# A change to a kernel

A Trainium2 kernel in Tile. Each change is traced through the code before it is run; then its result is given, and at the end why.

## The inputs

From the reference program:

~~~python
D_MODEL = 1024
BATCH = 1
SEQ = 512
DEPTH = 2
CHUNK = 64
N_A_LAYERS = DEPTH // 2
N_B_LAYERS = DEPTH - N_A_LAYERS
A_WIDTH = 2 * D_MODEL
A_GROUP_LEN = 128
A_HEAD_CH = 128
A_HEADS = A_WIDTH // A_HEAD_CH
B_HEAD_DIM = 64
B_HEADS = D_MODEL // B_HEAD_DIM
B_WIDTH = B_HEADS * B_HEAD_DIM
B_PREV_CHUNKS = 8
B_BAND = (B_PREV_CHUNKS + 1) * CHUNK
B_LEFT_PAD = B_PREV_CHUNKS * CHUNK
REL_CLIP = 256
N_REL = 2 * REL_CLIP + 1
EPS = 1e-6
NEG_INF = -1e30
DEPTH_2 = 1
HG_HEADS = 8
HG_DIM = 128
HG_WIDTH = HG_HEADS * HG_DIM
HG_CHUNK = 32
MLA_HEADS = 8
QK_NOPE = 128
QK_ROPE = 64
QK_DIM = QK_NOPE + QK_ROPE
V_DIM = 128
Q_LORA = 3 * D_MODEL // 8
KV_LORA = D_MODEL // 4
MLA_WIDTH = MLA_HEADS * V_DIM
Q_BLOCK = 128
ROPE_THETA = 10000.0
N_BRANCH = 2
IN_SPLITS = (HG_WIDTH, HG_WIDTH, HG_WIDTH, HG_WIDTH,
             Q_LORA, KV_LORA, QK_ROPE, MLA_WIDTH,
             N_BRANCH * D_MODEL)
IN_COLS = sum(IN_SPLITS)
_drawn_inputs = setup_inputs
def setup_inputs(seed=0):
    out = dict(first_inputs(seed))
    for name, value in second_inputs(seed + 1).items():
        if name != "x":
            out[name + "_2"] = value
    return out
def setup_inputs(seed=0):
    import zlib
    import numpy as np
    out = dict(_drawn_inputs(seed))
    spreads = {}
    factors = {'a_norm_g': 3.305,
     'a_ln_g': 8.0,
     'a_ln_b': 8.0,
     'kv_norm_g': 8.0,
     'b_norm_g': 8.0,
     'final_norm_g': 2.71,
     'norm_g_2': 5.962,
     'b_gate_2': 8.0,
     'lb_logits_2': 8.0,
     'hg_norm_g_2': 28.646,
     'q_a_g_2': 8.0,
     'kv_a_g_2': 8.0,
     'final_norm_g_2': 7.745}
    for name, (base, spread) in spreads.items():
        noise = np.random.default_rng([zlib.crc32(name.encode()), seed]).standard_normal(out[name].shape)
        drawn = base * np.exp(spread * noise) if base else spread * noise
        out[name] = __import__('jax').numpy.asarray(drawn.astype(out[name].dtype))
    for name, factor in factors.items():
        out[name] = (out[name] * factor).astype(out[name].dtype)
    return out
~~~

## The kernel

This version passes the check below. Parts that the changes do not touch are left out, as marked.

~~~python
from contextlib import ExitStack
import concourse.bass as bass
import concourse.tile as tile
from concourse import mybir
from concourse._compat import with_exitstack
F32 = mybir.dt.float32
F32R = mybir.dt.float32r
U32 = mybir.dt.uint32
ACTF = mybir.ActivationFunctionType
ALU = mybir.AluOpType
AX = mybir.AxisListType
S = 512
D = 1024
EPS = 1e-6
NEG = -1e30
GAIN_COLS = {"a": 0, "kv": 8, "b": 16, "f": 24, "n2": 32, "f2": 40, "bg": 48, "lb": 64, "hg": 80, "qa": 81, "kva": 84}
N_GAIN = 86
HANK = 639
FILL = [("cq", 0), ("cq", 1), ("cq", 2), ("ckv", 0), ("ckv", 1), ("kr", 0), ("g0", 0), ("g0", 1)]
def chunk_order():
    o = []
    o += [("av", g, j) for g in range(4) for j in range(4)]
    for h in range(9):
        o += [("au", h), ("az", h)]
    o += [("ao", 0, m) for m in range(8)]
    for h in range(9, 16):
        o += [("au", h), ("az", h)]
    o += [("ao", 1, m) for m in range(8)]
    o += [("bv", g, j) for g in range(2) for j in range(4)]
    o += [("bk", m) for m in range(8)]
    o += [("bq", g, j) for g in range(2) for j in range(4)]
    o += [("bz", m) for m in range(8)]
    o += [("bo", m) for m in range(8)]
    o += [("hi", g, j) for g in range(2) for j in range(4)]
    o += [("hz", g, j) for g in range(2) for j in range(4)]
    for h in range(8):
        o += [("hf", h), ("hq", h), FILL[h]]
    o += [("g0", m) for m in range(2, 8)]
    o += [("pa", m) for m in range(4)]
    o += [("vm", 0), ("vm", 1), ("qr", 0), ("qr", 1)]
    o += [("pa", m) for m in range(4, 8)]
    o += [("kn", 0), ("qn", 0), ("mz", 0), ("qn", 1), ("mz", 1), ("mz", 2)]
    o += [("kn", 1), ("qn", 2), ("mz", 3), ("mz", 4), ("qn", 3), ("mz", 5), ("mz", 6), ("mz", 7)]
    o += [("g1", m) for m in range(4)]
    for m in range(4):
        o += [("pb", m), ("g1", m + 4)]
    o += [("pb", m) for m in range(4, 8)]
    o += [("wo", g, j) for g in range(2) for j in range(4)]
    return o
ORDER = chunk_order()
WIDTH = {"qn": 768, "qr": 768}
@with_exitstack
def kernel_body(ctx: ExitStack, tc: tile.TileContext, wall, x_t, gains, ln_gb, ws_t, b_s, hank, c_mats,
                          c_scan, c_hgmask, c_causal, c_cos, c_sin, f2, out):
    nc = tc.nc
    ctx.enter_context(tc.manual_schedule())
    wp = ctx.enter_context(tc.tile_pool(name="wp", bufs=3))
    cp = ctx.enter_context(tc.tile_pool(name="cp", bufs=1))
    up = ctx.enter_context(tc.tile_pool(name="up", bufs=80))
    sp = ctx.enter_context(tc.tile_pool(name="sp", bufs=24))
    dp = ctx.enter_context(tc.tile_pool(name="dp", bufs=4))
    pp = ctx.enter_context(tc.tile_pool(name="pp", bufs=8, space=bass.MemoryType.PSUM))
    dr = ctx.enter_context(tc.tile_pool(name="dr", bufs=1, space=bass.MemoryType.DRAM))
    def U(dt=F32):
        return up.tile([128, S], dt, tag="u", name="u")
    fixed = {}
    def P(k=None):
        if k in fixed:
            return fixed[k]
        return pp.tile([128, S], F32, tag="p", name="p")
    def fix():
        fixed.update({k: P() for k in ("s0", "s1", "st", "t0", "t1", "av", "z0", "z1")})
    def Sm(n=4):
        return sp.tile([128, 16], F32, tag="s", name="s")[:, 0:n]
    def Dt():
        return dp.tile([128, 128], F32, tag="d", name="d")
    def mm(o, l, r, start, stop):
        nc.tensor.matmul(o, l, r, start=start, stop=stop)
    def tsl(t):
        return slice(t * 128, t * 128 + 128)
    act = nc.scalar.activation
    vec = nc.vector
    def tt(o, a, b, op):
        vec.tensor_tensor(o, a, b, op)
    def ts(o, a, s1, op0, s2=None, op1=None):
        if op1 is None:
            vec.tensor_scalar(o, a, s1, None, op0)
        else:
            vec.tensor_scalar(o, a, s1, s2, op0, op1)
    def stt(o, a, s, b, op0, op1):
        vec.scalar_tensor_tensor(o, a, s, b, op0, op1)
    def copy_a(o, a, scale=1.0):
        act(o, a, ACTF.Copy, scale=scale)
    def copy_v(o, a, scale=None):
        if scale is None:
            vec.tensor_copy(o, a)
        else:
            ts(o, a, scale, ALU.mult)
    bg = []
    def pump(n=1):
        for _ in range(n):
            if bg:
                bg.pop(0)()
    def drain():
        while bg:
            bg.pop(0)()
    class Weights:
        def __init__(self):
            self.i = 0
            self.nd = 0
            self.ns = 0
            self.raw = {}
            self.hl = {}
        def load(self):
            i = self.nd
            if i >= len(ORDER):
                return
            n = WIDTH.get(ORDER[i][0], 1024)
            r = wp.tile([128, 1024], F32, tag="raw", name="raw", bufs=3)
            if i == 0:
                nc.sync.dma_start(r[:, 0:512], wall[i, :, 0:512])
                nc.scalar.dma_start(r[:, 512:1024], wall[i, :, 512:1024])
            else:
# ... lines 124 to 126 left out
        def split(self, mid=None):
            i = self.ns
            if i >= len(ORDER):
                return
            while self.nd <= i:
                self.load()
            r, n = self.raw.pop(i)
            h = wp.tile([128, 1024], F32R, tag="wh", name="wh")
            l = wp.tile([128, 1024], F32R, tag="wl", name="wl")
            for a, b in ((0, 512), (512, 1024)) if i == 0 else ((0, n),):
                copy_a(h[:, a:b], r[:, a:b])
                tt(l[:, a:b], r[:, a:b], h[:, a:b], ALU.subtract)
                if mid is not None and a == 0:
                    mid()
            self.hl[i] = (h, l)
            self.ns += 1
        def next(self, key):
            i = self.i
            assert ORDER[i] == key, (i, ORDER[i], key)
            while self.ns <= i + 2 and self.ns < len(ORDER):
                self.split()
            while self.nd <= i + 4 and self.nd < len(ORDER):
                self.load()
            self.i += 1
            pump()
            return self.hl.pop(i)
    W = Weights()
    cm = cp.tile([128, 384], F32, name="cm")
    ident, flip, ones = cm[:, 0:128], cm[:, 128:256], cm[:, 256:384]
    gt = cp.tile([128, N_GAIN], F32, name="gt")
    mhalf = cp.tile([128, 16], F32, name="mhalf")
    def gain(name, m):
        c = GAIN_COLS[name] + m
        return gt[:, c:c + 1]
    nc.sync.dma_start(gt, gains)
    nc.gpsimd.memset(mhalf, -0.5)
    warm = U()
    vec.memset(warm, 0.0)
    copy_a(mhalf[:, 8:9], mhalf[:, 0:1])
    warm_ps = P()
    for _ in range(3):
        mm(warm_ps, warm[:, 0:128], warm, True, True)
    def fm_mm(ps, h, l, xs, w_of, kts, first, last):
        n = len(kts)
        for a, kt in enumerate(kts):
            mm(ps, w_of(h, kt), xs[kt][0], first and a == 0, False)
            mm(ps, w_of(l, kt), xs[kt][0], False, False)
        for a, kt in enumerate(kts):
            mm(ps, w_of(h, kt), xs[kt][1], False, last and a == n - 1)
    def w8(t, kt):
        return t[:, kt * 128:kt * 128 + 128]
    def fm(key, xs):
        h, l = W.next(key)
        ps = P()
        fm_mm(ps, h, l, xs, w8, range(8), True, True)
        return ps
    def fm_late(keys, xs, late=1, mid=None):
        hs = []
        pss = []
        for key in keys:
            h, l = W.next(key)
            ps = P()
            fm_mm(ps, h, l, xs, w8, range(8 - late), True, False)
            if mid is not None:
                mid()
                mid = None
            hs.append((h, l))
            pss.append(ps)
        for (h, l), ps in zip(hs, pss):
            fm_mm(ps, h, l, xs, w8, range(8 - late, 8), False, True)
        return pss
    def tm(name, g, xs, hooks=()):
        pss = [P() for _ in range(4)]
        for j in range(4):
            if j < len(hooks):
                hooks[j]()
            h, l = W.next((name, g, j))
            its = [(i, t) for i in range(2) for t in range(4)]
            if j == 3 and g:
                its = [(i, t) for t in range(4) for i in range(2)]
            for i, t in its:
                kt = 2 * j + i
                wh, wl = h[:, i * 512:i * 512 + 512], l[:, i * 512:i * 512 + 512]
                mm(pss[t], xs[kt][0][:, tsl(t)], wh, kt == 0, False)
                mm(pss[t], xs[kt][0][:, tsl(t)], wl, False, False)
                mm(pss[t], xs[kt][1][:, tsl(t)], wh, False, kt == 7)
        return pss
    class Stats:
        def __init__(self):
            self.acc = None
        def add(self, x, scale=1.0):
            sq = U()
            act(sq, x, ACTF.Square, scale=scale)
            if self.acc is None:
                self.acc = sq
            else:
                nc.gpsimd.tensor_tensor(self.acc, self.acc, sq, ALU.add)
        def add_all(self, xs):
            sq = [U() for _ in xs]
            for o, x in zip(sq, xs):
                act(o, x, ACTF.Square)
            for i in (1, 2, 3):
                nc.gpsimd.tensor_tensor(sq[0], sq[0], sq[i], ALU.add)
            for i in (5, 6, 7, 0):
                tt(sq[4], sq[4], sq[i], ALU.add)
            self.acc = sq[4]
        def cols(self):
            ps = P()
            for t in range(4):
                mm(ps[:, t:t + 1], self.acc[:, tsl(t)], ones[:, 0:1], True, True)
            self.acc = None
            return ps[:, 0:4]
    def rs_col(ms_src, n):
        ms, r = Sm(), Sm()
        ts(ms, ms_src, 1.0 / n, ALU.mult, EPS, ALU.add)
        nc.gpsimd.tensor_tensor(r, ms, mhalf[:, 0:4], ALU.pow)
        return r
    def bcast(rc):
        ps = P()
        for t in range(4):
            dg = Dt()
            ts(dg, ident, rc[:, t:t + 1], ALU.mult)
            mm(ps[:, tsl(t)], ones, dg, True, True)
        o = U()
        copy_a(o, ps)
        return o
    def split_scaled(x, g):
        h, l = U(F32R), U(F32R)
        copy_a(h, x, g)
        stt(l, x, g, h, ALU.mult, ALU.subtract)
        return h, l
    def split_plain(x):
        h, l = U(F32R), U(F32R)
        copy_a(h, x)
        tt(l, x, h, ALU.subtract)
        return h, l
    def normed(x, g, rbc):
        tmp = U()
        stt(tmp, x, g, rbc, ALU.mult, ALU.mult)
        return split_plain(tmp)
    def normed_bg(dst, xs, gs, rbc, per=1):
        tmps = {}
        hs = {}
        def step(i):
            if i < len(xs):
                tmps[i] = U()
                stt(tmps[i], xs[i], gs[i], rbc[0], ALU.mult, ALU.mult)
                hs[i] = U(F32R)
                copy_a(hs[i], tmps[i])
            if i > 0:
                l = U(F32R)
                tt(l, tmps.pop(i - 1), hs[i - 1], ALU.subtract)
                dst.append((hs[i - 1], l))
        n = len(xs) + 1
        for i0 in range(0, n, per):
            bg.append(lambda i0=i0: [step(i) for i in range(i0, min(n, i0 + per))])
    def norm_hooks(stats, box, pre=None):
        def h1():
            box["col"] = (pre or (lambda: rs_col(stats.cols(), D)))()
        def h2():
            box["bc"] = [bcast(box["col"])]
        return h1, h2
    X = []
    XS = []
# ... lines 291 to 298 left out
    def load_mix(i):
        b = U()
        nc.gpsimd.dma_start(b, bass.AP(b_s.tensor, b_s.offset + i * 512, [[0, 128], [1, 512]]))
        bs_t.append(b)
        w = U()
        nc.gpsimd.dma_start(w, ws_t[:, i * 512:i * 512 + 512])
        nc.gpsimd.memset(w.rearrange("p (h t) -> p h t", t=128)[64:128, :, 0:64], 0.0)
        ws_tiles.append(w)
# ... lines 307 to 315 left out
    V = [[None] * 4 for _ in range(4)]
    stats = [cp.tile([128, 24], F32, name=f"bn{t}") for t in range(4)]
    rbox = {}
    XN = []
    def nop():
        pass
    h1, h2 = norm_hooks(st, rbox)
    for g in range(4):
        pss = tm("av", g, XS, ((nop, nop, nop, h1), (nop, h2), (), ())[g])
# ... lines 325 to 343 left out
    def ln_group(g):
        gb, bb = U(), U()
        nc.gpsimd.dma_start(gb, bass.AP(ln_gb.tensor, ln_gb.offset + g * 512, [[0, 128], [1, 512]]))
        nc.gpsimd.dma_start(bb, bass.AP(ln_gb.tensor, ln_gb.offset + 2048 + g * 512, [[0, 128], [1, 512]]))
        def step(t):
            v = V[t][g]
            stt(v, v, mu[t][:, 0:1], gb, ALU.subtract, ALU.mult)
            stt(v, v, lrs[:, t:t + 1], bb, ALU.mult, ALU.add)
        for t in range(4):
            bg.append(lambda t=t: step(t))
    def gm_uz(h):
        ps = fm(("au", h), XN)
        u = U()
        act(u, ps, ACTF.Gelu_apprx_tanh)
        ps = fm(("az", h), XN)
        th, sz = U(), U()
        act(th, ps, ACTF.Tanh, scale=0.5)
        stt(sz, th, 1.0, ps, ALU.add, ALU.mult)
        return u, sz
    def gm_mix(h, u, sz):
        ps = P()
        g, o = h // 4, (h % 4) * 128
        for t in range(4):
            mm(ps[:, tsl(t)], V[t][g][:, o:o + 128], ws_tiles[g][:, o:o + 128], True, True)
        m = U()
        tt(m.rearrange("p (g t) -> p g t", t=128), ps.rearrange("p (g t) -> p g t", t=128),
           bs_t[g][:, o:o + 128].unsqueeze(1).broadcast_to((128, 4, 128)), ALU.add)
        stt(m, m, 0.5, u, ALU.mult, ALU.mult)
        tt(m, m, sz, ALU.mult)
        return split_plain(m)
    ln_group(0)
    pend = None
    Y = []
    X1 = [None] * 8
    for h in range(16):
        if h == 9:
# ... lines 380 to 383 left out
            Y = []
# ... lines 385 to 393 left out
    XK = []
    def a_fin(m, ps):
        tt(X[m], X[m], ps, ALU.add)
        XK.append(split_scaled(X[m], gain("kv", m)))
        stB.add(X[m])
    for m, ps in enumerate(fm_late([("ao", 1, 0), ("ao", 1, 1)], Y)):
        a_fin(m, ps)
    for m in range(2, 8):
        a_fin(m, fm(("ao", 1, m), Y))
    del Y, V
    VB = [[None] * 2 for _ in range(4)]
    XB = []
    for g in range(2):
        pss = tm("bv", g, XK, (nop,) + norm_hooks(stB, rbox) if g == 0 else ())
        if g == 0:
            r1 = rbox["col"]
            r1b = rbox["bc"][0]
            normed_bg(XB, X, [gain("b", kt) for kt in range(8)], [r1b])
        for t in range(4):
            v = U()
            copy_a(v, pss[t], r1[:, t:t + 1])
            VB[t][g] = v
    K = []
    for m in range(8):
        ps = fm(("bk", m), XK)
        k = U()
        tt(k, ps, r1b, ALU.mult)
        K.append(k)
    del XK
    def stack_hl(src, ro, eng):
        o = U(F32R)
        b = 64 - ro
        copy_a(o[ro:ro + 64, 128:512], src[ro:ro + 64, 128:512])
        eng.tensor_tensor(o[b:b + 64, 128:512], src[ro:ro + 64, 128:512], o[ro:ro + 64, 128:512], ALU.subtract)
        return o
    KD, KQ = {}, {}
    def b_dup(h):
        if h < 16:
            src = K[h // 2][64 * (h % 2):64 * (h % 2) + 64, :]
            kd = U()
            nc.sync.dma_start(kd[0:64, :], src)
            nc.sync.dma_start(kd[64:128, :], src)
            KD[h] = kd
    def q_stack(h):
        if h < 16:
            KQ[h] = (stack_hl(Q[h // 2], 64 * (h % 2), nc.gpsimd),) + KQ[h]
    def b_stack(h):
        if h < 16:
            kd = KD[h]
            kh, kl = U(F32R), U(F32R)
            copy_a(kh, kd)
            nc.gpsimd.tensor_tensor(kl, kd, kh, ALU.subtract)
            KQ[h] = kh, kl
    for h in range(3):
        b_dup(h)
    b_stack(0)
    b_stack(1)
    QT = [[None] * 2 for _ in range(4)]
    for g in range(2):
        pss = tm("bq", g, XB)
        for t in range(4):
            q = U()
            (copy_a if t % 2 else copy_v)(q, pss[t], 0.125)
            QT[t][g] = q
    def b_q(m):
        ps = P()
        for t in range(4):
            nc.tensor.transpose(ps[:, tsl(t)], QT[t][m // 4][:, (m % 4) * 128:(m % 4) * 128 + 128], flip)
        q = U()
        (copy_a if m % 2 else copy_v)(q, ps)
        return q
    Q = {}
    def softmax_max(get_in0, get_in1, scale):
        pr = [U(), U(), U()]
        def view(i):
            return (pr[1][:, 384:512], pr[2][:, 0:256], pr[1][:, 0:384], pr[0])[i]
        mx, nm, sm = Sm(), Sm(), Sm()
        for i in (3, 2, 0, 1):
            vec.tensor_tensor_reduce(view(i), get_in0(i), get_in1(i), 1.0, -3e38, ALU.add, ALU.max, mx[:, i:i + 1])
        ts(nm, mx, -scale, ALU.mult)
        return view, nm, sm
    def softmax_exp(view, nm, sm, scale):
        for i in (3, 2, 0, 1):
            act(view(i), view(i), ACTF.Exp, bias=nm[:, i:i + 1], scale=scale, accum_out=sm[:, i:i + 1])
    def softmax_norm(view, nm, sm):
        rs = Sm()
        vec.reciprocal(rs, sm)
        for i in (3, 2, 0, 1):
            ts(view(i), view(i), rs[:, i:i + 1], ALU.mult)
    def score_banks():
        b = [P("s0"), P("s1"), P("st")]
        return lambda i: (b[1][:, 384:512], b[2][:, 256:512], b[1][:, 0:384], b[0])[i]
    def transpose_probs(view, perm):
        b = [P("t0"), P("t1"), P("st")]
        spots = [b[0], b[1][:, 0:384], b[2][:, 0:256], b[1][:, 384:512]]
        for i in (3, 2, 0, 1):
            for kb in range(i + 1):
                nc.tensor.transpose(spots[kb][:, tsl(i - kb)], view(i)[:, tsl(kb)], perm)
        return b
    def evac_probs(b):
        o = [U(), U(), U()]
        copy_a(o[0], b[0])
        vec.tensor_copy(o[1], b[1])
        copy_a(o[2][:, 0:256], b[2][:, 0:256])
        return [o[0], o[1][:, 0:384], o[2][:, 0:256], o[1][:, 384:512]]
    def b_bias(h):
        hb = U()
        nc.sync.dma_start(hb, bass.AP(hank.tensor, hank.offset + h * HANK, [[1, 128], [1, 512]]))
        nc.gpsimd.memset(hb[64:128, 448:512], NEG)
        return hb
    bias_t = {0: b_bias(0), 1: b_bias(1)}
    def b_scores(h):
        m, ro = h // 2, 64 * (h % 2)
        sc = score_banks()
        kd, (qs, kh, kl) = KD.pop(h), KQ.pop(h)
        for i in (3, 2, 0, 1):
            n = 128 * (i + 1)
            if i:
                mm(sc(i), qs[:, tsl(i)], kh[:, 0:n], True, False)
                mm(sc(i), qs[:, tsl(i)], kl[:, 0:n], False, True)
            else:
                mm(sc(i), Q[m][ro:ro + 64, tsl(i)], kd[ro:ro + 64, 0:n], True, True)
        return sc
    def b_soft(h, sc):
        hb = bias_t.pop(h)
        if h + 2 < 16:
            bias_t[h + 2] = b_bias(h + 2)
        return softmax_max(sc, lambda i: hb[:, 384 - 128 * i:512], 1.0)
    def b_av(m, pts):
        ps = P("av")
        for kb in range(4):
            for hh in range(2):
                h = 2 * m + hh
                mm(ps[64 * hh:64 * hh + 64, kb * 128:512], VB[kb][h // 8][:, (h % 8) * 64:(h % 8) * 64 + 64],
                   pts[hh][kb], kb == 0, kb == 3)
        return ps
    def silu2(ps):
        th, sz = U(), U()
        act(th, ps, ACTF.Tanh, scale=0.5)
        stt(sz, th, 1.0, ps, ALU.add, ALU.mult)
        return sz
    def gated(ps, sz):
        y = U()
        stt(y, ps, 0.5, sz, ALU.mult, ALU.mult)
        h, l = U(F32R), U(F32R)
        copy_a(h, y)
        nc.gpsimd.tensor_tensor(l, y, h, ALU.subtract)
        return h, l
    YB = []
    SZ = {}
    PT = {}
    zst = {}
    def z_half(h):
        m = h // 2
        wh, wl, ps = zst[m]
        kts = range(4 * (h % 2), 4 * (h % 2) + 4)
        fm_mm(ps, wh, wl, XB, w8, kts, h % 2 == 0, h % 2 == 1)
    Q[0] = b_q(0)
    q_stack(0)
    q_stack(1)
    for m in range(1, 8):
        Q[m] = b_q(m)
    fix()
    zst[0] = W.next(("bz", 0)) + (P("z0"),)
    z_half(0)
    prev = b_soft(0, b_scores(0))
    softmax_exp(*prev, 1.0)
    softmax_norm(*prev)
    for h in range(16):
        cur = prev
        more, m, mp = h + 1 < 16, h // 2, h // 2 - 1
        av = h % 2 == 0 and h >= 2
        if h:
            z_half(h)
        b_stack(h + 2)
        if more:
            nsc = b_scores(h + 1)
        tb = transpose_probs(cur[0], flip)
        b_dup(h + 3)
        if more:
            prev = b_soft(h + 1, nsc)
        if h % 2:
            SZ[m] = silu2(zst.pop(m)[2])
        if av:
            avp = b_av(mp, (PT.pop(h - 2), PT.pop(h - 1)))
        if h % 2 and more:
            zst[m + 1] = W.next(("bz", m + 1)) + (P(("z0", "z1")[(m + 1) % 2]),)
        q_stack(h + 2)
        PT[h] = evac_probs(tb)
        if more:
            softmax_exp(*prev, 1.0)
        if av:
            YB.append(gated(avp, SZ.pop(mp)))
        if more:
            softmax_norm(*prev)
    fixed.clear()
    gn = Sm(8)
    tt(gn, gt[:, 24:32], gt[:, 32:40], ALU.mult)
    st1, st2 = Stats(), Stats()
    XO = []
    def b_fin(m, ps):
        tt(X[m], X[m], ps, ALU.add)
        XO.append(split_scaled(X[m], gn[:, m:m + 1]))
        st1.add(X[m])
        st2.add(X[m], gain("f", m))
    def last_pair():
        YB.append(gated(b_av(7, (PT.pop(14), PT.pop(15))), SZ.pop(7)))
    for m, ps in enumerate(fm_late([("bo", 0), ("bo", 1)], YB, mid=last_pair)):
        b_fin(m, ps)
    del XB, K, Q, QT, VB
    for m in range(2, 8):
        b_fin(m, fm(("bo", m), YB))
    del YB
    def res_scales():
        r3 = rs_col(st1.cols(), D)
        ms2 = st2.cols()
        a, b = Sm(), Sm()
        tt(a, r3, r3, ALU.mult)
        tt(b, a, ms2, ALU.mult)
        r4 = rs_col(b, D)
        rr = Sm()
        tt(rr, r3, r4, ALU.mult)
        rbox["r3"] = r3
        return rr
    VH = [[None] * 2 for _ in range(4)]
    XN = []
    x3d = dr.tile([128, 4, 1024], F32, name="x3d")
    for g in range(2):
        def h3():
            rbox["r3b"] = [bcast(rbox["r3"])]
        pss = tm("hi", g, XO, (nop,) + norm_hooks(None, rbox, res_scales) + (h3,) if g == 0 else ())
        if g == 0:
            rr = rbox["col"]
            normed_bg(XN, X, [gn[:, kt:kt + 1] for kt in range(8)], rbox["bc"], 3)
        for t in range(4):
            v = U()
            copy_a(v, pss[t], rr[:, t:t + 1])
            VH[t][g] = v
    del XO
    def spill(t):
        o = [U(), U()]
        for g in range(2):
            ps = P()
            for i in range(4):
                nc.tensor.transpose(ps[:, tsl(i)], X3[4 * g + i][:, tsl(t)], ident)
            copy_a(o[g], ps)
            nc.gpsimd.dma_start(x3d[:, t, g * 512:g * 512 + 512], o[g])
        if t == 3:
            X3.clear()
    def make_x3(i):
        for kt in (2 * i, 2 * i + 1):
            x3 = U()
            stt(x3, X[kt], gain("f", kt), rbox["r3b"][0], ALU.mult, ALU.mult)
            X3.append(x3)
    X3 = []
    for i in range(4):
        bg.append(lambda i=i: make_x3(i))
    for t in range(4):
        bg.append(lambda t=t: spill(t))
    lbw = [Sm(8) for _ in range(4)]
    mx8, l0, l1 = Sm(8), gt[:, 64:72], gt[:, 72:80]
    tt(mx8, l0, l1, ALU.max)
    tt(lbw[0], l0, mx8, ALU.subtract)
    tt(lbw[1], l1, mx8, ALU.subtract)
    act(lbw[0], lbw[0], ACTF.Exp)
    act(lbw[1], lbw[1], ACTF.Exp)
    lsum = Sm(8)
    tt(lsum, lbw[0], lbw[1], ALU.add)
    vec.reciprocal(lsum, lsum)
    lb_t = cp.tile([128, 16], F32, name="lb_t")
    lb, lb1 = lb_t[:, 0:8], lb_t[:, 8:16]
    tt(lb, lbw[0], lsum, ALU.mult)
    ts(lb1, lb, -1.0, ALU.mult, 1.0, ALU.add)
    SZ = [[None] * 2 for _ in range(4)]
    for g in range(2):
        pss = tm("hz", g, XN)
        for t in range(4):
            sg = U()
# ... lines 672 to 676 left out
    hg_m = up.tile([128, S], U32, tag="u", name="u")
# ... lines 678 to 682 left out
    def c32(t):
        return t.rearrange("p (n h c) -> p n h c", h=2, c=32)
    def c64(t):
        return t.rearrange("p (n c) -> p n c", c=64)
    class Head:
        pass
    def hg_f(h, ps):
        s = Head()
        s.h = h
        sf = U()
        act(sf, ps, ACTF.Sigmoid)
        s.f = U()
        ts(s.f, sf, lb1[:, h:h + 1], ALU.mult, lb[:, h:h + 1], ALU.add)
        return s
    def hg_q(s, ps):
        sg = U()
        act(sg, ps, ACTF.Sigmoid)
        s.q = U()
        tt(s.q, ps, sg, ALU.mult)
# ... lines 702 to 713 left out
        s.km, s.kp, s.qm, s.qp, s.qq = U(), U(), U(), U(), U()
# ... lines 715 to 718 left out
        def scaled(o, a, n0, n1, c0, c1):
            tt(c64(o)[:, n0:n1:2, :], c64(a)[:, n0:n1:2, :], dn[:, c0:c1:2].unsqueeze(2).broadcast_to((128, (n1 - n0 + 1) // 2, 64)),
               ALU.mult)
# ... lines 722 to 726 left out
    def hg_scores(s):
        ps, pt = P(), P()
# ... lines 729 to 740 left out
        vec.copy_predicated(s.p, hg_m, ps)
    def vh(s, t):
        return VH[t][s.h // 4][:, (s.h % 4) * 128:(s.h % 4) * 128 + 128]
    def hg_state(s):
        ps = P()
        for G in range(3):
            mm(ps[:, tsl(G)], s.kt[:, tsl(G)], vh(s, G), True, True)
        s.w = U()
        vec.tensor_copy(s.w[:, 0:128], ps[:, 0:128])
        for G in (1, 2):
            stt(s.w[:, tsl(G)], s.w[:, tsl(G - 1)], s.dg[:, G - 1:G], ps[:, tsl(G)], ALU.mult, ALU.add)
    def hg_out(s):
        ps = P()
        ss, sq = Sm(), U()
        for G in range(4):
            mm(ps[:, tsl(G)], s.p[:, tsl(G)], vh(s, G), True, G == 0)
            if G:
                mm(ps[:, tsl(G)], s.qq[:, tsl(G)], s.w[:, tsl(G - 1)], False, True)
        for G in range(4):
            act(sq[:, tsl(G)], ps[:, tsl(G)], ACTF.Square, accum_out=ss[:, G:G + 1])
        s.o = ps
        s.r = rs_col(ss, 128)
    def hg_y(s):
        y = U()
        for G in range(4):
            stt(y[:, tsl(G)], s.o[:, tsl(G)], s.r[:, G:G + 1],
                SZ[G][s.h // 4][:, (s.h % 4) * 128:(s.h % 4) * 128 + 128], ALU.mult, ALU.mult)
        s.y = y
    def hg_t(s):
        ps = P()
        for G in range(4):
            nc.tensor.transpose(ps[:, tsl(G)], s.y[:, tsl(G)], ident)
        YA.append(split_scaled(ps, gain("hg", 0)))
    cos_t, sin_t, caus = U(), U(), U()
# ... lines 775 to 777 left out
    def rope(ps):
        a, b, o = U(), U(), U()
        tt(a, ps, cos_t, ALU.mult)
        for j in range(4):
            i = j ^ 1
            tt(b[32 * j:32 * j + 32], ps[32 * i:32 * i + 32], sin_t[32 * j:32 * j + 32], ALU.mult)
        tt(o, a, b, ALU.add)
        return o
    hb_g = Sm(16)
    ts(hb_g, gt[:, 48:64], 0.5, ALU.mult)
    def gate_out(ps, col):
        o = U()
        act(o, ps, ACTF.Tanh, bias=hb_g[:, col:col + 1], scale=0.5)
        return o
    def gate(key, col):
        return gate_out(fm(key, XN), col)
    YA, G0, cq, ckv = [], [], [], []
    stq, stk = Stats(), Stats()
    def fill(h):
        key = FILL[h]
        ps = fm(key, XN)
        if key[0] == "kr":
            rbox["kp"] = rope(ps)
        elif key[0] == "g0":
            G0.append(gate_out(ps, key[1]))
        else:
            c = U()
            copy_a(c, ps)
            (stq if key[0] == "cq" else stk).add(ps)
            (cq if key[0] == "cq" else ckv).append(c)
    prev = prev2 = None
    for h in range(10):
        if h < 8:
            s = hg_f(h, fm(("hf", h), XN))
        else:
            s = None
            G0.append(gate(("g0", 2 * h - 14), 2 * h - 14))
        if prev is not None:
            hg_scores(prev)
        if prev2 is not None:
            hg_y(prev2)
        if h < 8:
            hg_q(s, fm(("hq", h), XN))
        else:
            G0.append(gate(("g0", 2 * h - 13), 2 * h - 13))
        if prev is not None:
            hg_state(prev)
        if prev2 is not None:
            hg_t(prev2)
        if h < 8:
            hg_prep(s)
            fill(h)
        if prev is not None:
            hg_out(prev)
        prev, prev2 = s, prev
    del VH, pm, kma, scan_m, hg_m, SZ
    kp = rbox["kp"]
    rq, rk = rs_col(stq.cols(), 384), rs_col(stk.cols(), 256)
    G0.append(gate(("g0", 6), 6))
    rqb, rkb = bcast(rq), bcast(rk)
    CQ, CK = [], []
    normed_bg(CK, ckv, [gain("kva", m) for m in range(2)], [rkb])
    normed_bg(CQ, cq, [gain("qa", m) for m in range(3)], [rqb])
    G0.append(gate(("g0", 7), 7))
    MA = []
    def proj_a(m):
        ps = fm(("pa", m), YA)
        stt(G0[m], G0[m], 1.0, ps, ALU.add, ALU.mult)
        MA.append(G0[m])
    for m in range(4):
        proj_a(m)
    VM = [[None] * 2 for _ in range(4)]
    for g in range(2):
        h, l = W.next(("vm", g))
        for t in range(4):
            ps = P()
            for kt in range(2):
                wh, wl = h[:, kt * 512:kt * 512 + 512], l[:, kt * 512:kt * 512 + 512]
                mm(ps, CK[kt][0][:, tsl(t)], wh, kt == 0, False)
                mm(ps, CK[kt][0][:, tsl(t)], wl, False, False)
                mm(ps, CK[kt][1][:, tsl(t)], wh, False, kt == 1)
            v = U()
            copy_a(v, ps)
            VM[t][g] = v
    def small_fm(h, l, j, xs):
        n = len(xs)
        ps = P()
        fm_mm(ps, h, l, xs, lambda w, kt: w[:, (j * n + kt) * 128:(j * n + kt) * 128 + 128], range(n), True, True)
        return ps
    QR = []
    for i in range(2):
        h, l = W.next(("qr", i))
        for j in range(2):
            QR.append(rope(small_fm(h, l, j, CQ)))
    for m in range(4, 8):
        proj_a(m)
    del YA
    QN, KN = {}, {}
    def load_kn(i):
        h, l = W.next(("kn", i))
        for j in range(4):
            k = U()
            copy_a(k, small_fm(h, l, j, CK))
            KN[4 * i + j] = k
    def load_qn(i):
        h, l = W.next(("qn", i))
        for j in range(2):
            q = U()
            copy_a(q, small_fm(h, l, j, CQ))
            QN[2 * i + j] = q
    QS = {}
    def m_stack(h):
        if h < 8:
            QS[h] = stack_hl(QR[h // 2], 64 * (h % 2), vec)
    def m_scores(h):
        sc = score_banks()
        ro = 64 * (h % 2)
        qs = QS.pop(h)
        for i in (3, 2, 0, 1):
            n = 128 * (i + 1)
            mm(sc(i), QN[h][:, tsl(i)], KN[h][:, 0:n], True, False)
            if i:
                mm(sc(i), qs[:, tsl(i)], kph[:, 0:n], False, False)
                mm(sc(i), qs[:, tsl(i)], kpl[:, 0:n], False, True)
            else:
                mm(sc(i), QR[h // 2][ro:ro + 64, tsl(i)], kp[ro:ro + 64, 0:n], False, True)
        del QN[h], KN[h]
        m_stack(h + 2)
        return softmax_max(sc, lambda i: caus[:, 384 - 128 * i:512], 192.0 ** -0.5)
    def m_av(h, pt):
        ps = P("av")
        for kb in range(4):
            mm(ps[:, kb * 128:512], VM[kb][h // 4][:, (h % 4) * 128:(h % 4) * 128 + 128], pt[kb], kb == 0, kb == 3)
        return ps
    YM = []
    SZ = {}
    kph, kpl = split_plain(kp)
    m_stack(0)
    m_stack(1)
    load_kn(0)
    load_qn(0)
    prev = m_scores(0)
    softmax_exp(*prev, 192.0 ** -0.5)
    softmax_norm(*prev)
    last = None
    for h in range(8):
        cur = prev
        if h + 1 < 8:
            if h + 1 == 4:
                load_kn(1)
            if (h + 1) % 2 == 0:
                load_qn((h + 1) // 2)
            prev = m_scores(h + 1)
            softmax_exp(*prev, 192.0 ** -0.5)
            softmax_norm(*prev)
        SZ[h] = silu2(fm(("mz", h), XN))
        pt = evac_probs(transpose_probs(cur[0], ident))
        if last is not None:
            YM.append(gated(m_av(h - 1, last), SZ.pop(h - 1)))
        last = pt
    G1 = [gate(("g1", 0), 8)]
    YM.append(gated(m_av(7, last), SZ.pop(7)))
    for m in range(1, 4):
        G1.append(gate(("g1", m), 8 + m))
    MG = []
    for m in range(8):
        ps = fm(("pb", m), YM)
        b = U()
        stt(b, G1[m], 1.0, ps, ALU.add, ALU.mult)
        tt(b, b, MA[m], ALU.add)
        MG.append(split_scaled(b, 0.5))
        if m < 4:
            G1.append(gate(("g1", m + 4), 12 + m))
    del XN, YM, MA, G1
    X4 = [[U(), U()] for _ in range(4)]
    gb = [U(), U()]
    for g in range(2):
        nc.gpsimd.dma_start(gb[g], bass.AP(f2.tensor, f2.offset + g * 512, [[0, 128], [1, 512]]))
        for t in range(4):
            nc.gpsimd.dma_start(X4[t][g], x3d[:, t, g * 512:g * 512 + 512])
    ss, ms, rf = Sm(8), Sm(4), Sm(4)
    def o_sum(g, t, ps):
        x = X4[t][g]
        tt(x, x, ps, ALU.add)
        act(U(), x, ACTF.Square, accum_out=ss[:, 4 * g + t:4 * g + t + 1])
    pss = tm("wo", 0, MG)
    for t in range(4):
        o_sum(0, t, pss[t])
        ts(ms[:, t:t + 1], ss[:, t:t + 1], 1.0 / D, ALU.mult, EPS, ALU.add)
        tt(X4[t][0], X4[t][0], gb[0], ALU.mult)
    pss = tm("wo", 1, MG)
    for t in range(4):
        o_sum(1, t, pss[t])
        m, r = ms[:, t:t + 1], rf[:, t:t + 1]
        stt(m, ss[:, 4 + t:5 + t], 1.0 / D, m, ALU.mult, ALU.add)
        nc.gpsimd.tensor_tensor(r, m, mhalf[:, 0:1], ALU.pow)
        copy_a(X4[t][0], X4[t][0], r)
        stt(X4[t][1], X4[t][1], r, gb[1], ALU.mult, ALU.mult)
        nc.scalar.dma_start(out[t * 128:t * 128 + 128, 0:512], X4[t][0])
        nc.sync.dma_start(out[t * 128:t * 128 + 128, 512:1024], X4[t][1])
def pack(inputs):
    import numpy as np
    f = {k: np.asarray(v) for k, v in inputs.items()}
    aw, ao = f["a_w_in"][0], f["a_w_out"][0]
    wkv, wqz, bo = f["w_kv"], f["b_w_qz"][0], f["b_w_out"][0]
    w2, uq, ukv = f["w_in_2"][0], f["w_uq_2"][0], f["w_ukv_2"][0]
    pa, pb, wo = f["w_proj_a_2"][0], f["w_proj_b_2"][0], f["w_out_2"][0]
    def fmaj(w, c, r=0):
        return w[r:r + 1024, c:c + 128].reshape(8, 128, 128).transpose(1, 0, 2)
    def tmaj(w, c, j):
        return w[j * 256:j * 256 + 256, c:c + 512].reshape(2, 128, 512).transpose(1, 0, 2)
    def low(w):
        return w.reshape(-1, 128, w.shape[1]).transpose(1, 0, 2)
    def chunk(key):
        n, a = key[0], key[1]
        if n == "av":
            return tmaj(aw, 2048 + 512 * a, key[2])
        if n == "bv":
            return tmaj(wkv, 1024 + 512 * a, key[2])
        if n == "bq":
            return tmaj(wqz, 512 * a, key[2])
        if n == "hi":
            return tmaj(w2, 2048 + 512 * a, key[2])
        if n == "hz":
            return tmaj(w2, 3072 + 512 * a, key[2])
        if n == "wo":
            return tmaj(wo, 512 * a, key[2])
        if n == "ao":
            return fmaj(ao, 128 * key[2], 1024 * a)
        if n == "kr":
            kr = w2[:, 4736:4800]
            return fmaj(np.concatenate([kr, kr], axis=1), 0)
        if n == "vm":
            return low(np.concatenate([ukv[:, h * 256 + 128:h * 256 + 256] for h in range(4 * a, 4 * a + 4)], axis=1))
        if n == "kn":
            return np.stack([low(ukv[:, h * 256:h * 256 + 128]) for h in range(4 * a, 4 * a + 4)], axis=1)
        if n == "qn":
            return np.stack([low(uq[:, h * 192:h * 192 + 128]) for h in (2 * a, 2 * a + 1)], axis=1)
        if n == "qr":
            return np.stack([low(np.concatenate([uq[:, h * 192 + 128:h * 192 + 192] for h in (2 * q, 2 * q + 1)], axis=1))
                             for q in (2 * a, 2 * a + 1)], axis=1)
        src, base = {"au": (aw, 0), "az": (aw, 4096), "bk": (wkv, 0), "bz": (wqz, 1024), "bo": (bo, 0),
                     "hf": (w2, 1024), "hq": (w2, 0), "cq": (w2, 4096), "ckv": (w2, 4480),
                     "mz": (w2, 4800), "g0": (w2, 5824), "g1": (w2, 6848), "pa": (pa, 0), "pb": (pb, 0)}[n]
        return fmaj(src, base + 128 * a)
    wall = np.zeros((len(ORDER), 128, 1024), np.float32)
    for i, key in enumerate(ORDER):
        c = chunk(key).reshape(128, -1)
        wall[i, :, :c.shape[1]] = c
    def cols(v):
        return np.asarray(v).reshape(-1, 128).T
# ... lines 1029 to 1053 left out
def kernel(**inputs):
# ... lines 1055 to 1061 left out
    args = [nc.dram_tensor(k, a.shape, _mybir.dt.from_np(a.dtype), kind="ExternalInput").ap() for k, a in arrays.items()]
    out = nc.dram_tensor("out_0_dram", (512, 1024), _mybir.dt.float32, kind="ExternalOutput").ap()
# ... lines 1064 to 1068 left out
~~~

## The check

Each version is built for the chip and then run in the instruction-level simulator with its race detector on. The run must end, and the outputs must be finite and agree with the reference within bounds. A version can fail by a data race, a semaphore race, a deadlock, NaN or inf, wrong values, a read of memory that it has not written, or a refusal by the build. The simulator fills memory that was never written with NaN and refuses most reads of bytes that still belong to an earlier tile. Tile gives a tile its slot at its first write; tiles of one tag take their slots in the order in which the code first writes them, while other ready work may be reordered; a deadlock over slots is found when the kernel is built.

## Change 1, to the kernel above

~~~diff
--- before.py
+++ after.py
@@ -37,10 +37,9 @@
         o += [("hf", h), ("hq", h), FILL[h]]
     o += [("g0", m) for m in range(2, 8)]
     o += [("pa", m) for m in range(4)]
-    o += [("vm", 0), ("vm", 1), ("qr", 0), ("qr", 1)]
-    o += [("pa", m) for m in range(4, 8)]
-    o += [("kn", 0), ("qn", 0), ("mz", 0), ("qn", 1), ("mz", 1), ("mz", 2)]
-    o += [("kn", 1), ("qn", 2), ("mz", 3), ("mz", 4), ("qn", 3), ("mz", 5), ("mz", 6), ("mz", 7)]
+    o += [("vm", 0), ("vm", 1), ("qr", 0), ("pa", 4), ("kn", 0), ("qn", 0)]
+    o += [("pa", 5), ("pa", 6), ("qr", 1), ("pa", 7)]
+    o += [("mz", 0), ("qn", 1), ("mz", 1), ("kn", 1), ("mz", 2), ("qn", 2), ("mz", 3), ("mz", 4), ("qn", 3), ("mz", 5), ("mz", 6), ("mz", 7)]
     o += [("g1", m) for m in range(4)]
     for m in range(4):
         o += [("pb", m), ("g1", m + 4)]
@@ -58,7 +57,7 @@
     cp = ctx.enter_context(tc.tile_pool(name="cp", bufs=1))
     up = ctx.enter_context(tc.tile_pool(name="up", bufs=80))
     sp = ctx.enter_context(tc.tile_pool(name="sp", bufs=24))
-    dp = ctx.enter_context(tc.tile_pool(name="dp", bufs=4))
+    dp = ctx.enter_context(tc.tile_pool(name="dp", bufs=16))
     pp = ctx.enter_context(tc.tile_pool(name="pp", bufs=8, space=bass.MemoryType.PSUM))
     dr = ctx.enter_context(tc.tile_pool(name="dr", bufs=1, space=bass.MemoryType.DRAM))
     def U(dt=F32):
@@ -68,6 +67,10 @@
         if k in fixed:
             return fixed[k]
         return pp.tile([128, S], F32, tag="p", name="p")
+    rot = []
+    def P3():
+        rot.append(0)
+        return P(("z0", "z1", "av")[len(rot) % 3])
     def fix():
         fixed.update({k: P() for k in ("s0", "s1", "st", "t0", "t1", "av", "z0", "z1")})
     def Sm(n=4):
@@ -175,9 +178,9 @@
             mm(ps, w_of(h, kt), xs[kt][1], False, last and a == n - 1)
     def w8(t, kt):
         return t[:, kt * 128:kt * 128 + 128]
-    def fm(key, xs):
+    def fm(key, xs, bank=None):
         h, l = W.next(key)
-        ps = P()
+        ps = (bank or P)()
         fm_mm(ps, h, l, xs, w8, range(8), True, True)
         return ps
     def fm_late(keys, xs, late=1, mid=None):
@@ -448,13 +451,6 @@
         b_dup(h)
     b_stack(0)
     b_stack(1)
-    QT = [[None] * 2 for _ in range(4)]
-    for g in range(2):
-        pss = tm("bq", g, XB)
-        for t in range(4):
-            q = U()
-            (copy_a if t % 2 else copy_v)(q, pss[t], 0.125)
-            QT[t][g] = q
     def b_q(m):
         ps = P()
         for t in range(4):
@@ -548,17 +544,30 @@
         wh, wl, ps = zst[m]
         kts = range(4 * (h % 2), 4 * (h % 2) + 4)
         fm_mm(ps, wh, wl, XB, w8, kts, h % 2 == 0, h % 2 == 1)
-    Q[0] = b_q(0)
-    q_stack(0)
-    q_stack(1)
-    for m in range(1, 8):
+    QT = [[None] * 2 for _ in range(4)]
+    def q_first():
+        for m in range(4):
+            Q[m] = b_q(m)
+            if m == 0:
+                q_stack(0)
+                q_stack(1)
+    def soft_first():
+        v = b_soft(0, b_scores(0))
+        softmax_exp(*v, 1.0)
+        softmax_norm(*v)
+        rbox["b"] = v
+    for g in range(2):
+        pss = tm("bq", g, XB, (nop, q_first, soft_first) if g else ())
+        for t in range(4):
+            q = U()
+            (copy_a if t % 2 else copy_v)(q, pss[t], 0.125)
+            QT[t][g] = q
+    zst[0] = W.next(("bz", 0)) + (P(),)
+    z_half(0)
+    for m in range(4, 8):
         Q[m] = b_q(m)
+    prev = rbox.pop("b")
     fix()
-    zst[0] = W.next(("bz", 0)) + (P("z0"),)
-    z_half(0)
-    prev = b_soft(0, b_scores(0))
-    softmax_exp(*prev, 1.0)
-    softmax_norm(*prev)
     for h in range(16):
         cur = prev
         more, m, mp = h + 1 < 16, h // 2, h // 2 - 1
@@ -846,6 +855,11 @@
         MA.append(G0[m])
     for m in range(4):
         proj_a(m)
+    def split_ps(ps):
+        h, l = U(F32R), U(F32R)
+        copy_a(h, ps)
+        tt(l, ps, h, ALU.subtract)
+        return h, l
     VM = [[None] * 2 for _ in range(4)]
     for g in range(2):
         h, l = W.next(("vm", g))
@@ -856,87 +870,130 @@
                 mm(ps, CK[kt][0][:, tsl(t)], wh, kt == 0, False)
                 mm(ps, CK[kt][0][:, tsl(t)], wl, False, False)
                 mm(ps, CK[kt][1][:, tsl(t)], wh, False, kt == 1)
-            v = U()
-            copy_a(v, ps)
-            VM[t][g] = v
+            if t < 3:
+                VM[t][g] = split_ps(ps)
+            else:
+                VM[t][g] = U()
+                copy_a(VM[t][g], ps)
     def small_fm(h, l, j, xs):
         n = len(xs)
-        ps = P()
+        ps = P3()
         fm_mm(ps, h, l, xs, lambda w, kt: w[:, (j * n + kt) * 128:(j * n + kt) * 128 + 128], range(n), True, True)
         return ps
     QR = []
-    for i in range(2):
+    def load_qr(i):
         h, l = W.next(("qr", i))
         for j in range(2):
             QR.append(rope(small_fm(h, l, j, CQ)))
-    for m in range(4, 8):
-        proj_a(m)
-    del YA
     QN, KN = {}, {}
     def load_kn(i):
         h, l = W.next(("kn", i))
         for j in range(4):
-            k = U()
-            copy_a(k, small_fm(h, l, j, CK))
-            KN[4 * i + j] = k
+            KN[4 * i + j] = split_ps(small_fm(h, l, j, CK))
     def load_qn(i):
         h, l = W.next(("qn", i))
         for j in range(2):
-            q = U()
-            copy_a(q, small_fm(h, l, j, CQ))
-            QN[2 * i + j] = q
+            QN[2 * i + j] = split_ps(small_fm(h, l, j, CQ))
     QS = {}
     def m_stack(h):
         if h < 8:
-            QS[h] = stack_hl(QR[h // 2], 64 * (h % 2), vec)
+            QS[h] = stack_hl(QR[h // 2], 64 * (h % 2), nc.gpsimd)
+    D0 = {}
+    def m_first(h):
+        if h < 8:
+            D0[h] = Dt(), Dt()
+            for o, (a, b) in zip(D0[h], (QN[h], KN[h])):
+                nc.gpsimd.tensor_tensor(o, a[:, 0:128], b[:, 0:128], ALU.add)
     def m_scores(h):
         sc = score_banks()
         ro = 64 * (h % 2)
-        qs = QS.pop(h)
+        qs, (qh, ql), (kh, kl), (q0, k0) = QS.pop(h), QN.pop(h), KN.pop(h), D0.pop(h)
         for i in (3, 2, 0, 1):
             n = 128 * (i + 1)
-            mm(sc(i), QN[h][:, tsl(i)], KN[h][:, 0:n], True, False)
             if i:
+                mm(sc(i), qh[:, tsl(i)], kh[:, 0:n], True, False)
+                mm(sc(i), qh[:, tsl(i)], kl[:, 0:n], False, False)
+                mm(sc(i), ql[:, tsl(i)], kh[:, 0:n], False, False)
                 mm(sc(i), qs[:, tsl(i)], kph[:, 0:n], False, False)
                 mm(sc(i), qs[:, tsl(i)], kpl[:, 0:n], False, True)
             else:
+                mm(sc(i), q0, k0, True, False)
                 mm(sc(i), QR[h // 2][ro:ro + 64, tsl(i)], kp[ro:ro + 64, 0:n], False, True)
-        del QN[h], KN[h]
-        m_stack(h + 2)
-        return softmax_max(sc, lambda i: caus[:, 384 - 128 * i:512], 192.0 ** -0.5)
+        return sc
+    def m_soft(sc):
+        return softmax_max(sc, lambda i: caus[:, 384 - 128 * i:512], MSC)
+    def m_evac(b):
+        hl, p3 = [], Dt()
+        src = (b[0], b[1][:, 0:384], b[2][:, 0:256])
+        for ps in src:
+            n = ps.shape[1]
+            hl.append((U(F32R)[:, 0:n], U(F32R)[:, 0:n]))
+        for (h, l), ps in zip(hl, src):
+            copy_a(h, ps)
+            tt(l, ps, h, ALU.subtract)
+        copy_a(p3, b[1][:, 384:512])
+        return hl, p3
     def m_av(h, pt):
-        ps = P("av")
-        for kb in range(4):
-            mm(ps[:, kb * 128:512], VM[kb][h // 4][:, (h % 4) * 128:(h % 4) * 128 + 128], pt[kb], kb == 0, kb == 3)
+        hl, p3 = pt
+        ps = P3()
+        c = slice((h % 4) * 128, (h % 4) * 128 + 128)
+        for kb in range(3):
+            (vh, vl), (ph, pl), o = VM[kb][h // 4], hl[kb], ps[:, kb * 128:512]
+            mm(o, vh[:, c], ph, kb == 0, False)
+            mm(o, vl[:, c], ph, False, False)
+            mm(o, vh[:, c], pl, False, False)
+        mm(ps[:, 384:512], VM[3][h // 4][:, c], p3, False, True)
         return ps
+    MSC = 192.0 ** -0.5
+    kph, kpl = split_plain(kp)
+    load_qr(0)
+    m_stack(0)
+    m_stack(1)
+    proj_a(4)
+    load_kn(0)
+    load_qn(0)
+    m_first(0)
+    m_first(1)
+    proj_a(5)
+    prev = m_soft(m_scores(0))
+    softmax_exp(*prev, MSC)
+    proj_a(6)
+    softmax_norm(*prev)
+    load_qr(1)
+    m_stack(2)
+    proj_a(7)
+    del YA
     YM = []
     SZ = {}
-    kph, kpl = split_plain(kp)
-    m_stack(0)
-    m_stack(1)
-    load_kn(0)
-    load_qn(0)
-    prev = m_scores(0)
-    softmax_exp(*prev, 192.0 ** -0.5)
-    softmax_norm(*prev)
-    last = None
+    fix()
     for h in range(8):
         cur = prev
-        if h + 1 < 8:
-            if h + 1 == 4:
-                load_kn(1)
-            if (h + 1) % 2 == 0:
-                load_qn((h + 1) // 2)
-            prev = m_scores(h + 1)
-            softmax_exp(*prev, 192.0 ** -0.5)
+        more = h < 7
+        zps = fm(("mz", h), XN, P3)
+        if more:
+            nsc = m_scores(h + 1)
+        tb = transpose_probs(cur[0], ident)
+        if more:
+            prev = m_soft(nsc)
+        SZ[h] = silu2(zps)
+        if h:
+            avp = m_av(h - 1, pt)
+        if more:
+            softmax_exp(*prev, MSC)
+        if h:
+            YM.append(gated(avp, SZ.pop(h - 1)))
+        if h in (0, 2, 4):
+            load_qn(h // 2 + 1)
+        if h == 1:
+            load_kn(1)
+        pt = m_evac(tb)
+        m_stack(h + 3)
+        if more:
             softmax_norm(*prev)
-        SZ[h] = silu2(fm(("mz", h), XN))
-        pt = evac_probs(transpose_probs(cur[0], ident))
-        if last is not None:
-            YM.append(gated(m_av(h - 1, last), SZ.pop(h - 1)))
-        last = pt
+        m_first(h + 2)
+    fixed.clear()
     G1 = [gate(("g1", 0), 8)]
-    YM.append(gated(m_av(7, last), SZ.pop(7)))
+    YM.append(gated(m_av(7, pt), SZ.pop(7)))
     for m in range(1, 4):
         G1.append(gate(("g1", m), 8 + m))
     MG = []
@@ -965,16 +1022,21 @@
         o_sum(0, t, pss[t])
         ts(ms[:, t:t + 1], ss[:, t:t + 1], 1.0 / D, ALU.mult, EPS, ALU.add)
         tt(X4[t][0], X4[t][0], gb[0], ALU.mult)
-    pss = tm("wo", 1, MG)
-    for t in range(4):
-        o_sum(1, t, pss[t])
-        m, r = ms[:, t:t + 1], rf[:, t:t + 1]
-        stt(m, ss[:, 4 + t:5 + t], 1.0 / D, m, ALU.mult, ALU.add)
-        nc.gpsimd.tensor_tensor(r, m, mhalf[:, 0:1], ALU.pow)
+    def o_store(t):
+        r = rf[:, t:t + 1]
         copy_a(X4[t][0], X4[t][0], r)
         stt(X4[t][1], X4[t][1], r, gb[1], ALU.mult, ALU.mult)
         nc.scalar.dma_start(out[t * 128:t * 128 + 128, 0:512], X4[t][0])
         nc.sync.dma_start(out[t * 128:t * 128 + 128, 512:1024], X4[t][1])
+    pss = tm("wo", 1, MG)
+    for t in range(4):
+        o_sum(1, t, pss[t])
+        if t:
+            o_store(t - 1)
+        m = ms[:, t:t + 1]
+        stt(m, ss[:, 4 + t:5 + t], 1.0 / D, m, ALU.mult, ALU.add)
+        nc.gpsimd.tensor_tensor(rf[:, t:t + 1], m, mhalf[:, 0:1], ALU.pow)
+    o_store(3)
 def pack(inputs):
     import numpy as np
     f = {k: np.asarray(v) for k, v in inputs.items()}
~~~

### Trace

1. Diff, in order.
 - `chunk_order`: the chunks from `("vm", 0)` to `("mz", 7)` get a new order.
 - `dp`: 4 to 16 buffers of [128,128] F32.
 - `P3` cycles through bank names z0, z1, av; `fm` gains `bank`.
 - Q section: the `bq` pass moves later; `q_first` and `soft_first` become hooks of its second group; bz 0 gets a plain `P()` before `fix()`.
 - MLA: `VM`, `KN`, `QN` become F32R high/low pairs in tag "u"; `D0` and `p3` use tag "d"; `m_evac` and `m_av` use pairs; `proj_a(5..7)` move after `load_kn(0)`; `fix()` surrounds the head loop.
 - Output: the store of t-1 is issued after `o_sum(1, t, ..)`.

2. Does ORDER match the calls? After pa 0..3 come vm 0, vm 1, `load_qr(0)`, `proj_a(4)`, `load_kn(0)`, `load_qn(0)`, `proj_a(5)`, `proj_a(6)`, `load_qr(1)`, `proj_a(7)`. The loop gives mz0, qn1 (h=0), mz1, kn1 (h=1), mz2, qn2 (h=2), mz3, mz4, qn3 (h=4), mz5, mz6, mz7. Each agrees with the new lists, so `assert ORDER[i] == key` holds.

3. Are CK and CQ filled in time? `normed_bg` queues 3 + 4 steps. Pumps come at g0 7, pa 0..3, vm 0, vm 1: seven. CK needs the first three before vm 0, and CQ all seven before qr 0. Both hold.

4. SBUF bytes for `dp`. Per partition: up 80*2048 = 163840; wp 9*4096 = 36864; sp 24*64 = 1536; dp 16*512 = 8192; cm 1536; gt 344, 352 if rounded to 32; mhalf 64; four bn tiles 384; lb_t 64. The sum is 212832. The Trainium skill's SBUF page gives about 208 KiB usable, 212992 bytes. That is at about the limit; further cp tiles may stand in the left-out lines, so the fit stays open.

5. Q section banks. In `tm("bq", 1, ..)` four `pss` banks are live after j=0. `q_first` writes four more, each evacuated at once by `b_q`. Then `soft_first` needs three. Does a live `pss` bank block them? The unchanged hz pass settles how slots go: g=1 pumps `spill(1..3)`, six tiles, beside four live `pss`, which only works if any released slot can be reused. So the three score banks take banks freed by `b_q`. QT[t][0] exists for m = 0..3 (`m // 4` is 0), and m = 4..7 run after g=1 is stored.

6. bz 0 in a plain bank beside eight fixed ones. Slots come at first write. Until `silu2` at h=1 the live banks are this one plus s0, s1, st, t0, t1: six. av and z1 are first written at h=2, z0 at h=4. Eight at most, so no blockage.

7. The "u" count during the early softmax: X 8, XB 16, K 8, VB 8, QT 4, KD 3, KQ pairs 4, bias 3, Q 4, q stacks 2, pr 3, r1b 1 = 64. Below 80.

8. MLA "u" count, at the last write of `load_kn(0)`. Which tiles still have a later reader?
 - XN: 8 pairs, 16, read by mz and g1.
 - YA: 8 pairs, 16. `fm(("pa", m), YA)` reads all of them for m = 5, 6, 7, now after `load_kn(0)`.
 - G0: 8, kept in MA or awaiting `proj_a`.
 - CK: 2 pairs, 4, read by `load_kn(1)`.
 - CQ: 3 pairs, 6, read by the qn loads and `load_qr(1)`.
 - VM: per g, three pairs plus one single, 7; both g give 14.
 - kp, kph, kpl: 3.
 - cos_t, sin_t, caus: 3; `load_qr(1)` still needs the first two.
 Subtotal 70. `load_qr(0)` leaves two QR tiles: 72; QR[0] is read by `m_scores(0)`. `m_stack(0)` and `m_stack(1)` add one each: 74.

9. `load_kn(0)` runs `split_ps` four times, each `h, l = U(F32R), U(F32R)`. After j=0: 76; j=1: 78; j=2: 80; j=3 wants slots 81 and 82. `up` has `bufs=80`. The KN pairs have no reader before `m_first` and `m_scores`, and KN[3] itself is read much later.

10. Was something counted that dies earlier? rqb, rkb, ckv and cq are last read in the pumped steps, and are not counted. The rope temporaries a and b are not counted. YA cannot be dropped: `proj_a(7)` still reads it. In the earlier version pa 4..7 came before `load_kn(0)`, and VM and KN were single, so the sum was XN 16, G0 8, CK 4, CQ 6, VM 8, kp tiles 3, constants 3, QR 4, QS 2, KN 4 = 58. The overrun comes from the moved `proj_a` together with the pairs.

11. Could reordered work free a slot? The 16 YA slots are released only after pa 7. Its PSUM tile comes in tag "p" after the three score banks of `m_scores(0)`. Those first writes read QN[0] and D0[0], and QN[0] is a "u" tile first written after KN[3]. So KN[3] waits for YA or other live tiles, and pa 7 waits behind KN[3] in tag order. CK, CQ, VM, XN, G0, kp and QS likewise have their last readers after QN or KN writes. The cycle is closed on any allowed order.

12. Even past that point, `load_qn(0)` adds 4 (86) and `softmax_max` adds 3 (89) before `del YA`. An error of one or two in the count would therefore not rescue the build.

13. MLA loop banks. P3 has three names. At h=1 zps is read by `silu2`, avp by `gated`, and only then does `load_kn(1)` cycle the names; nothing live is overwritten. st holds sc(1) in 256:512 and transposes in 0:256. `start` clears bits and not data, as the Trainium skill's PSUM page says, and the groups are complete when the next opens.

14. `m_evac` and `m_av` shapes: sources are 512, 384 and 256 columns, against outputs `ps[:, kb * 128:512]` of the same widths; p3 is 128 against 384:512. The PSUM reads are by ScalarE and VectorE. `m_first` reads only SBUF on GpSimd, which is legal.

15. Output: `o_store(t - 1)` reads rf[:, t-1], written in the previous trip; `o_store(3)` follows the last pow. Nothing is read unwritten.

16. Weighing. The SBUF total is tight but undecided. The "u" shortage is certain: 82 live tiles against 80 slots at `load_kn(0)`, growing to 89, with the releasing matmuls behind the blocked writes. The forecast is a slot deadlock, found as the kernel is built.

Verdict before the run: it deadlocks (chance of passing: 5 in 100).

### Result

The version deadlocked.

~~~text
DeadlockException: Deadlock detected!
Tile u_8270 (needed by I-8272, InstActivation from kernel.py::96) is waiting for a slot of tag 'u' (without tag= or offset=, a tile's tag is its name) of pool 'up' (bufs=80); all of that tag's slots are held by u_5510, u_5514, u_5516, u_5520, u_5522, u_5556, u_5558, u_5562, u_5564, u_5568, u_5570, u_5604, u_5606, u_5610, u_5612, u_5614, u_6058, u_6059, u_6060, u_6493, u_6494, u_6690, u_6691, u_6886, u_6887, u_7083, u_7084, u_7151, u_7284, u_7285, u_7350, u_7478, u_7479, u_7544, u_7595, u_7653, u_7668, u_7669, u_7721, u_7759, u_7766, u_7767, u_7819, u_7859, u_7886, u_7896, u_7898, u_7932, u_796 [cut]
Tile raw_8320 (needed by I-8321, InstDMACopy from kernel.py::127) is waiting for a slot of tag 'raw' (without tag= or offset=, a tile's tag is its name) of pool 'wp' (bufs=3); all of that tag's slots are held by raw_8196, raw_8228, raw_8278.
If the tiles on a line above must be live at the same time, raise bufs= for their tag or give some of them another tag.
  line 1126, in kernel: with _tile.TileContext(nc) as tc:
~~~

## Trying a fix

Steps 8 to 11 found this. The message's u_8270, blocked with all 80 slots of pool 'up' held, fits step 9's KN[3]; its u list is cut. The raw_8320 line is likely a consequence. Pa 5 to 7 must precede `load_kn(0)`, releasing YA's 16 tiles.

~~~diff
--- before.py
+++ after.py
@@ -38,6 +38,7 @@
     o += [("g0", m) for m in range(2, 8)]
     o += [("pa", m) for m in range(4)]
-    o += [("vm", 0), ("vm", 1), ("qr", 0), ("pa", 4), ("kn", 0), ("qn", 0)]
-    o += [("pa", 5), ("pa", 6), ("qr", 1), ("pa", 7)]
+    o += [("vm", 0), ("vm", 1), ("qr", 0)]
+    o += [("pa", m) for m in range(4, 8)]
+    o += [("kn", 0), ("qn", 0), ("qr", 1)]
     o += [("mz", 0), ("qn", 1), ("mz", 1), ("kn", 1), ("mz", 2), ("qn", 2), ("mz", 3), ("mz", 4), ("qn", 3), ("mz", 5), ("mz", 6), ("mz", 7)]
     o += [("g1", m) for m in range(4)]
@@ -950,18 +951,16 @@
     m_stack(0)
     m_stack(1)
-    proj_a(4)
+    for m in range(4, 8):
+        proj_a(m)
+    del YA
     load_kn(0)
     load_qn(0)
     m_first(0)
     m_first(1)
-    proj_a(5)
     prev = m_soft(m_scores(0))
     softmax_exp(*prev, MSC)
-    proj_a(6)
+    load_qr(1)
     softmax_norm(*prev)
-    load_qr(1)
     m_stack(2)
-    proj_a(7)
-    del YA
     YM = []
     SZ = {}
~~~

With YA gone, 58 tiles stand before `load_kn(0)`, 70 after `load_qn(0)`, 73 with the softmax tiles and at most 77 inside `load_qr(1)`. In the head loop the highest count is 78, at the end of h=2, so 80 slots suffice, narrowly. ORDER again matches the calls. The remaining risks are the SBUF total, at about the limit before left-out lines, and a race or a value error in the Q or MLA parts that the deadlock hid. Chance of passing: 77 in 100.

The patched version passed the check.

The pass confirms that completing all eight `pa` chunks before `load_kn(0)` leaves enough `u` slots; it tests neither count, 77 nor 78, and the patched version was not run on a chip. The 73 leaves out that `m_scores(0)` is the last reader of five of the 70 tiles: the QN[0] pair, the KN[0] pair and QS[0]. With them returned it is 68, and the count inside `load_qr(1)` reaches 72, so 77 is only an upper bound. The patch cures the fault. It gives up the overlap of pa 5 to 7 with the first MLA scores and softmax. "must precede" is too strong: parking G0 tiles in DRAM, as `x3d` does for others, could also return slots.

## Why change 1 failed

First writes of one tag keep code order, as "The check" states, so a write that finds no free slot also holds back every later first write of its tag. A slot returns after its tile's last reader, which fits the counts and the pass. Before the change, YA's last readers, pa 4 to 7, came before `load_kn(0)`, and VM and KN were single tiles.

On a chip. The build stops while the instructions are being ordered, so no program exists and nothing reaches a chip.

The trace in hindsight. The forecast of a slot deadlock was right. Steps 8, 9 and 11 decided it.

Step 12 is false at "`softmax_max` adds 3 (89)", repeated in step 16 as "growing to 89". `m_scores(0)` is the last reader of the QN[0] pair, the KN[0] pair and QS[0], so 5 slots can return first: 86 - 5 + 3 = 84. The 86 stands, and 84 is still above 80.

Three smaller slips change no conclusion. Step 10 counts three constants for the earlier version, but there `cos_t` and `sin_t` had their last reader in `rope` for `("qr", 1)`, before `load_kn(0)`, so its sum is 56 and not 58. Step 11 says that the first writes of the score banks read D0[0]: `s0`, `s1` and `st` are first written for i = 3, 2 and 1, all from QN[0], and D0[0] enters only at i = 0, in the bank `s1` already written. Step 7 counts `r1b`, the four QT tiles and `K[0]`, and also `KD[0]` and the three tiles of `KQ[0]`, whose last reader is `b_scores(0)`. All of these have their last readers before the `pr` tiles are first written, so 64 is at least ten too high.

Step 4 left the SBUF total open. The patched version keeps `dp` at 16 buffers and passed, so the total fits, left-out `cp` tiles included.

To carry over. When a change adds tiles of a tag, as high/low pairs do, or moves the last readers of its tiles later, add up every tile of that tag still to be read at each new first write, and compare with `bufs`. Then check whether the work that would free a slot sits behind the blocked write.
